# A change to a kernel

A Trainium2 kernel in raw Bass for eight cores. Each change is traced through the code before it is run; then its result is given, and at the end why.

## The inputs

From the reference program:

~~~python
D_MODEL = 1024
BATCH = 8
SEQ = 2048
DEPTH = 4
DEC_BATCH = 128
DEC_SEQ = 8
D_A = D_MODEL // 2
D_B = D_MODEL // 2
CONV_A = 31
CONV_B = 3
D_IN_EVEN = 2 * D_A + 3 * D_B
D_C = D_MODEL
C_HEADS = 8
C_HEAD_DIM = D_C // C_HEADS
CHUNK = 128
D_FF = 4 * D_MODEL
N_EVEN = (DEPTH + 1) // 2
N_ODD = DEPTH // 2
N_MOD = 6
EPS = 1e-6
def setup_inputs(seed: int = 0) -> dict:
    key = jax.random.key(seed)
    ks = iter(list(jax.random.split(key, 32)))
    def nrm(shape, scale):
        return jax.random.normal(next(ks), shape, jnp.float32) * scale
    d = D_MODEL
    return {
        'x_prompt': nrm((BATCH, SEQ, d), 1.0),
        'x_sample': nrm((DEC_BATCH, DEC_SEQ, d), 1.0),
        'state_conv_a': nrm((N_EVEN, DEC_BATCH, CONV_A - 1, D_A), 0.5),
        'state_conv_b': nrm((N_EVEN, DEC_BATCH, CONV_B - 1, D_B), 0.5),
        'c_prompt': nrm((BATCH, d), 1.0),
        'c_sample': nrm((DEC_BATCH, d), 1.0),
        'w_in_ab': nrm((N_EVEN, d, D_IN_EVEN), d ** -0.5),
        'conv_a_w': nrm((N_EVEN, CONV_A, D_A), CONV_A ** -0.5),
        'conv_a_b': nrm((N_EVEN, D_A), 0.02),
        'ln_a_g': 1.0 + nrm((N_EVEN, D_A), 0.02),
        'ln_a_b': nrm((N_EVEN, D_A), 0.02),
        'conv_b_w': nrm((N_EVEN, CONV_B, D_B), CONV_B ** -0.5),
        'w_out_ab': nrm((N_EVEN, D_A + D_B, d), (D_A + D_B) ** -0.5),
        'w_in_c': nrm((N_ODD, d, 2 * D_C), d ** -0.5),
        'b_in_c': nrm((N_ODD, 2 * D_C), 0.02),
        'ln_v_g': 1.0 + nrm((N_ODD, D_C), 0.02),
        'ln_v_b': nrm((N_ODD, D_C), 0.02),
        'w_s': nrm((N_ODD, C_HEADS, CHUNK, CHUNK), CHUNK ** -0.5),
        'b_s': 1.0 + nrm((N_ODD, C_HEADS, CHUNK), 0.02),
        'w_out_c': nrm((N_ODD, D_C, d), D_C ** -0.5),
        'w_ada': nrm((DEPTH, d, N_MOD * d), 0.3 * d ** -0.5),
        'b_ada': nrm((DEPTH, N_MOD * d), 0.05),
        'norm_g': 1.0 + nrm((DEPTH, 2, d), 0.02),
        'w_ff1': nrm((DEPTH, d, D_FF), d ** -0.5),
        'w_ff2': nrm((DEPTH, D_FF, d), D_FF ** -0.5),
        'final_g': 1.0 + nrm((d,), 0.02),
    }
~~~

## The kernel

This version passes the check below. Parts that the changes do not touch are left out, as marked.

~~~python
import numpy as np
from contextlib import ExitStack
import concourse.bass as bass
import concourse.mybir as mybir
from concourse.bass_utils import run_bass_kernel_spmd
F32 = mybir.dt.float32
BF16 = mybir.dt.bfloat16
AF = mybir.ActivationFunctionType
ALU = mybir.AluOpType
D = 1024
KC = 8
SEQ = 2048
NS = 16
DSQ = 8
NSAMP = NS * DSQ
DEPTH = 4
EPS = 1e-6
NCORES = 8
NE = 2
NO = 2
NBLK = 2
PB = SEQ // NBLK
NT = (NSAMP + PB, PB)
TB = NT[0]
SEG = (((0, 384), (384, 384), (768, 384)), ((0, 512), (512, 512)))
LAST = (2, 1)
NB = 5
NRING = 5
NSQ = 3
LAG = 4
R_NG = 0
R_FG = 64
R_BADA = 72
R_CAB = 264
R_LAG = 272
R_LAB = 280
R_CBW = 288
R_BU = 312
R_LVG = 328
R_LVB = 344
NCOL = 360
class Signals:
    def __init__(self, nc, stack, known):
        self.nc, self.stack, self.known = nc, stack, known
        self.sems, self.count, self.value = {}, {}, {}
    def sem(self, name):
        if name not in self.sems:
            self.sems[name] = self.stack.enter_context(self.nc.semaphore(name))
        return self.sems[name]
    def inc(self, name, *key, by=1):
        self.count[name] = self.count.get(name, 0) + by
        self.value[(name,) + key] = self.count[name]
        return self.sem(name), by
    def at(self, name, *key):
        return self.sem(name), (1 if self.known is None else self.known[(name,) + key])
class Banks:
    def __init__(self, sig, tiles, ring):
        self.sig, self.tiles, self.ring = sig, tiles, ring
        self.n, self.held = 0, [None] * len(tiles)
    def fill(self, *key):
        bank = self.n % self.ring
        before, self.held[bank] = self.held[bank], key
        self.n += 1
        self.sig.value[("bank",) + key] = bank
        known = self.sig.known
        free = None if before is None else (("any",) if known is None else known[("drain",) + before])
        return self.tiles[bank], free and self.sig.at(*free), self.sig.inc("full%d" % bank, *key)
    def read(self, *key):
        bank = 0 if self.sig.known is None else self.sig.known[("bank",) + key]
        return self.tiles[bank], self.sig.at("full%d" % bank, *key)
    def take(self, *key):
        bank = self.n % self.ring
        before, self.held[bank] = self.held[bank], key
        self.n += 1
        self.sig.value[("bank",) + key] = bank
        known = self.sig.known
        free = None if before is None else (("any",) if known is None else known[("drain",) + before])
        return self.tiles[bank], free and self.sig.at(*free)
    def taken(self, *key):
        return self.tiles[0 if self.sig.known is None else self.sig.known[("bank",) + key]]
    def drain(self, key, signal):
        self.sig.value[("drain",) + key] = signal
        return self.read(*key)
    def full(self, *key):
        return self.read(*key)[1]
def segs(b):
    return range(len(SEG[b]))
def span(b, s):
    return SEG[b][s]
def samp(b, s):
    return b == 0 and s == 0
def pspan(b, s):
    o, n = SEG[b][s]
    if samp(b, s):
        o, n = o + NSAMP, n - NSAMP
    return o, n, o - (NSAMP if b == 0 else 0)
def tiles_of(b):
    return NT[b] // 128
def seg_of(b, ti):
    return ti * 128 // SEG[b][0][1]
def f2_order(b):
    return [(g, s) for g in range(6) for s in segs(b)] + [(g, s) for s in segs(b) for g in (6, 7)]
def f1_order(b):
    return [(oc, s) for s in segs(b) for oc in range(8)] + [(oc, s) for oc in range(8, 32) for s in segs(b)]
def ahead(b, l, i):
    if b > 0 or l < DEPTH - 1 or i not in (3, 4, 5, 6, 12, 13, 14, 15):
        return ()
    return [(i // 12, 2 * (i % 9 - 3) + d) for d in range(2)]
def pieces(b, s):
    rows = [(q, "p", lo, min(lo + 352, PB + 28)) for lo in range(0, PB + 28, 352) for q in range(4)]
    if b == 0:
        rows += [(q, "s", lo, lo + 288) for lo in (0, 288) for q in range(4)]
    n = -(-len(rows) // len(segs(b)))
    return [(i,) + rows[i] for i in range(n * s, min(n * s + n, len(rows)))]
def by_act(i):
    return i % 5 in (0, 2, 4)
def ug_order(b):
    return [(j, s) for j in range(8) for s in segs(b)]
def weight_tasks():
    out = [("ada", 0, g) for g in range(4)]
    for b in range(NBLK):
        for l in range(DEPTH):
            first = b == 0 and l == 0
            if l % 2 == 0:
                out += [("ea", b, l, g) for g in range(2)]
                if first:
                    out += [("ada", 0, 4), ("ada", 0, 5)]
                out.append(("eb", b, l, 0))
                if first:
                    out += [("ada", 0, 6), ("ada", 0, 7)]
                out.append(("eb", b, l, 1))
                if first:
                    out += [("ada", 0, 8), ("ada", 0, 9)]
                out.append(("eb", b, l, 2))
                if first:
                    out += [("ada", 0, 10), ("ada", 0, 11)]
            else:
                out += [("ov", b, l, g) for g in range(2)] + [("ou", b, l, g) for g in range(2)]
            out += [("out", b, l, g) for g in range(2)]
            more = b == 0 and l + 1 < DEPTH
            out += [("f1", b, l, 0), ("f1", b, l, 1)]
            if more:
                out += [("ada", l + 1, 0), ("ada", l + 1, 1)]
            for g in range(2, 8):
                out.append(("f1", b, l, g))
                if more:
                    out.append(("ada", l + 1, g))
            for g in range(8):
                out.append(("f2", b, l, g))
                if more and g < 4:
                    out.append(("ada", l + 1, 8 + g))
                if b == 0 and l == DEPTH - 1 and g in (0, 4):
                    out += [("xb", g // 4, 0), ("xb", g // 4, 1)]
    return out
def emit(nc, stack, known):
    def din(name, shape):
        return nc.dram_tensor(name, list(shape), F32, kind="ExternalInput").ap()
    def dout(name, shape):
        return nc.dram_tensor(name, list(shape), F32, kind="ExternalOutput").ap()
    x_in = [din("x_b%d" % b, [128, KC, NT[b]]) for b in range(NBLK)]
    sa = din("sa", [NE, 128, 4, 30 * NS])
    sb = din("sb", [NE, 128, 4, 2 * NS])
# ... lines 163 to 182 left out
    inc, at = sig.inc, sig.at
    ps = Banks(sig, [stack.enter_context(nc.psum_tensor("ps%d" % i, [128, 512], F32)) for i in range(8)], NRING)
    top = {"at": (nc.sbuf_base + 31) // 32 * 32}
    def place(name, shape, dt):
        n = int(np.prod(shape)) * (4 if dt == F32 else 2)
        off = top["at"]
        top["at"] = off + (n + 31) // 32 * 32
        return nc.alloc_sbuf_tensor_at(name, [128] + list(shape), dt, offset=off)
    identb = place("identb", (128,), BF16)
    onesM = place("onesM", (128,), BF16)
# ... lines 193 to 201 left out
    wsT = place("wsT", (8, 128), BF16)
# ... lines 203 to 243 left out
    vraw = [place("vraw%d" % i, (D,), F32) for i in range(3)]
    vnb = place("vnb", (9, D), BF16)
    stat = place("stat", (9, 16), F32)
    vrs = place("vrs", (9, 4), F32)
    lng = place("lng", (D,), F32)
    lnb = place("lnb", (D,), F32)
    vo = place("vo", (D,), F32)
    C = place("C", (8, 128), F32)
# ... lines 252 to 256 left out
    W = weight_tasks()
    order = {t: i for i, t in enumerate(W)}
    def wslot(*t):
        i = order[t]
        return {"f2": ring32, "xb": ringx}.get(t[0], ring8)[i % NB]
    def wfull(*t):
        return at("wfull%d" % (order[t] % NB), *t)
    def col(r):
        return colT[:, r:r + 1]
    def msc(l, m, k):
        r = l * 48 + m * 8 + k
        return modsP[:, r:r + 1]
    def ms16(l, m, k0, n):
        a = modsS[l % 2][:, m * 8 + k0:m * 8 + k0 + n, :]
        return a.unsqueeze(2).to_broadcast([128, n, DSQ, NS])
    def mixed(l):
        return mo if l % 2 == 0 else mod_
    def prog_pe(pe):
        sqn = {"n": 0}
        def next_sq():
            sqn["n"] += 1
            return sqs[(sqn["n"] - 1) % NSQ]
        def stat_mm(b, ni, s, k):
            o, n = span(b, s)
            slot = next_sq()
            if k == 0:
                if ni % 4 == 1:
                    pe.wait_ge(*at("var", b, ni // 2, s))
                elif ni > 0:
                    pe.wait_ge(*at("lnr", b, ni - 1, s))
            pe.wait_ge(*at("sq", b, ni, s, k))
            pe.matmul(ps.tiles[NRING + s][:, 0:n], onesM[:, :], slot[:, 0:n], start=(k == 0), stop=(k == KC - 1)).then_inc(
                *inc("sqfree", b, ni, s, k))
        def ahead_mm(s, k):
            slot = next_sq()
            if k == 0:
                t, free = ps.take("xsum", s)
                if free:
                    pe.wait_ge(*free)
            else:
                t = ps.taken("xsum", s)
            pe.wait_ge(*at("sq", 1, 0, s, k))
            pe.matmul(t[:, :], onesM[:, :], slot[:, :], start=(k == 0), stop=(k == KC - 1)).then_inc(
                *inc("sqfree", 1, 0, s, k))
        def ada(l, g):
            pe.wait_ge(*wfull("ada", l, g))
            wt = wslot("ada", l, g)
            t, free, full = ps.fill("ada", l, g)
            if free:
                pe.wait_ge(*free)
            for k in range(KC):
                for q in range(4):
                    mm = pe.matmul(t[32 * q:32 * q + 32, 0:128], cT[:, k, :], wt[:, k, q * 128:(q + 1) * 128],
                                   start=(k == 0), stop=(k == KC - 1))
            mm.then_inc(*full)
# ... lines 312 to 324 left out
        def out_proj(b, l):
            src = mixed(l)
            for s in segs(b):
                for g in range(2):
                    if s == 0:
                        pe.wait_ge(*wfull("out", b, l, g))
                    for oc in range(4):
                        if g == 0 and oc == 0:
                            for k in range(KC):
                                pe.wait_ge(*at("mo" if l % 2 == 0 and k < 4 else "mo2", b, l, s, k))
                        gemm(b, wslot("out", b, l, g), oc, s, ("out", b, l, s, 4 * g + oc), src)
                        i = 8 * s + 4 * g + oc - 2
                        if i >= 0:
                            stat_mm(b, 2 * l + 1, i // 8, i % 8)
# ... lines 339 to 375 left out
        def squares_sum(b, l, j):
            for s in segs(b):
                o, n = span(b, s)
                slot = next_sq()
                if j == 0:
                    pe.wait_ge(*at("lnr", *((b, 2 * l) if (b, l) != (1, 0) else (0, 2 * DEPTH)), s))
                pe.wait_ge(*at("sq", b, ("ln", l), s, j))
                pe.matmul(ps.tiles[NRING + s][:, 0:n], onesM[:, :], slot[:, 0:n], start=(j == 0), stop=(j == 3)).then_inc(
                    *inc("sqfree", b, ("ln", l), s, j))
        def means(b, l):
            for s in segs(b):
                o, n = span(b, s)
                t, free, full = ps.fill("m1", b, l, s)
                if free:
                    pe.wait_ge(*free)
                for j in range(4):
                    pe.wait_ge(*at("accb", b, l, s, j))
                    mm = pe.matmul(t[:, 0:n], onesM[:, :], mo[:, j, o:o + n], start=(j == 0), stop=(j == 3))
                mm.then_inc(*full)
        def gated(b, l, q, stack=None):
            wt = wslot("eb", b, l, q // 4)
            if q % 4 == 0:
                pe.wait_ge(*wfull("eb", b, l, q // 4))
            for s in segs(b):
                gemm(b, wt, q % 4, s, (("bx", "bc", "bb")[q % 3], b, l, q // 3, s), h)
                if stack is not None:
                    stacks(b, l, stack, s)
# ... lines 403 to 414 left out
                            stat_mm(*((b, 2 * l, LAST[b]) if (b, l) != (1, 0) else (0, 2 * DEPTH, LAST[0])), KC - 1)
            if first:
                ada(0, 4)
                ada(0, 5)
            for j in range(4):
                gated(b, l, 2 * j, stack=j)
                if j > 0:
                    squares_sum(b, l, j - 1)
                gated(b, l, 2 * j + 1)
                conv(b, l, j)
                if first:
                    ada(0, 6 + j)
            gated(b, l, 8)
            squares_sum(b, l, 3)
            means(b, l)
            for q in range(9, 12):
                gated(b, l, q)
            if first:
                ada(0, 10)
                ada(0, 11)
            out_proj(b, l)
        def odd(b, l):
            per = SEG[b][0][1] // 128
            for ti in range(tiles_of(b)):
                s = seg_of(b, ti)
                for g in range(2):
                    if ti == 0:
                        pe.wait_ge(*wfull("ov", b, l, g))
                    wt = wslot("ov", b, l, g)
                    t, free, full = ps.fill("ov", b, l, ti, g)
                    if free:
                        pe.wait_ge(*free)
                    for k in range(KC):
                        if ti % per == 0 and g == 0:
                            pe.wait_ge(*at("h", b, 2 * l, s, k))
                            if samp(b, s) and k % 4 == 0:
                                pe.wait_ge(*at("hs", 2 * l, k // 4))
                        mm = pe.matmul(t[:, :], h[:, k, ti * 128:(ti + 1) * 128], wt[:, k, :],
                                       start=(k == 0), stop=(k == KC - 1))
                    mm.then_inc(*full)
                    if ti == 0 and g == 1:
                        stat_mm(b, 2 * l, LAST[b], KC - 1)
            pe.wait_ge(*at("wsT", b, l))
            for hh in range(2):
                t, free, full = ps.fill("rows", b, l, hh)
                if free:
                    pe.wait_ge(*free)
                pe.matmul(t[:, :], onesM[:, :], wsT[:, 4 * hh:4 * hh + 4, :].rearrange("p a b -> p (a b)"),
                          start=True, stop=True).then_inc(*full)
            ug_ = ug_order(b)
            for i, (j, s) in enumerate(ug_):
                if j % 4 == 0 and s == 0:
                    pe.wait_ge(*wfull("ou", b, l, j // 4))
                gemm(b, wslot("ou", b, l, j // 4), j % 4, s, ("ou", b, l, s, j), h)
                if i >= LAG:
                    gate(b, l, *ug_[i - LAG])
            for j, s in ug_[len(ug_) - LAG:]:
                gate(b, l, j, s)
            out_proj(b, l)
        def gate(b, l, j, s):
            o, n = span(b, s)
            t, free, full = ps.fill("gate", b, l, s, j)
            if free:
                pe.wait_ge(*free)
            for c in range(n // 128):
                ti = o // 128 + c
                if j == 0:
                    pe.wait_ge(*at("vnb", b, l, ti))
                rhs = wsTs[:, j, :] if b == 0 and ti == 0 else wsT[:, j, :]
                mm = pe.matmul(t[:, c * 128:(c + 1) * 128], vnb[:, ti, j * 128:(j + 1) * 128], rhs, start=True, stop=True)
            mm.then_inc(*full)
        def ffn(b, l):
# ... lines 487 to 535 left out
    def prog_act(act):
        sqn = {"n": 0, "keys": []}
        def next_sq(*key):
            i = sqn["n"]
            sqn["n"] += 1
            sqn["keys"].append(key)
            if i >= NSQ:
                act.wait_ge(*at("sqfree", *sqn["keys"][i - NSQ]))
            return sqs[i % NSQ]
        def square(b, ni, s, k):
            o, n = span(b, s)
            slot = next_sq(b, ni, s, k)
            if ni > 0:
                act.wait_ge(*at("x", b, ni, s, k))
            act.activation(out=slot[:, 0:n], in_=x[:, k, o:o + n], func=AF.Square).then_inc(*inc("sq", b, ni, s, k))
        def rsqrt(b, ni, s):
            o, n = span(b, s)
            act.wait_ge(*at("sqfree", b, ni, s, KC - 1))
            act.activation(out=rs[:, o:o + n], in_=ps.tiles[NRING + s][:, 0:n], func=AF.Ln, bias=EPS).then_inc(
                *inc("lnr", b, ni, s))
            act.wait_ge(*at("lnr", b, ni, s))
            act.activation(out=rs[:, o:o + n], in_=rs[:, o:o + n], func=AF.Exp, scale=-0.5).then_inc(
                *inc("rs", b, ni, s))
        def ahead_square(s, k):
            slot = next_sq(1, 0, s, k)
            act.wait_ge(*wfull("xb", s, k // 4))
            act.activation(out=slot[:, :], in_=wslot("xb", s, k // 4)[:, k % 4, :], func=AF.Square).then_inc(
                *inc("sq", 1, 0, s, k))
        def ahead_rsqrt(s):
            o, n = span(1, s)
            t = ps.taken("xsum", s)
            sig.value[("drain", "xsum", s)] = ("lnx", s)
            act.wait_ge(*at("sqfree", 1, 0, s, KC - 1))
            act.activation(out=rs[:, o:o + n], in_=t[:, 0:n], func=AF.Ln, bias=EPS).then_inc(*inc("lnx", s))
            act.wait_ge(*at("lnx", s))
            act.activation(out=rs[:, o:o + n], in_=rs[:, o:o + n], func=AF.Exp, scale=-0.5).then_inc(
                *inc("rs", 1, 0, s))
        def shift(b, ni, s, k0, k1):
            po, pn, q = pspan(b, s)
            for k in range(k0, k1):
                act.wait_ge(*at("nt", b, ni, s, k))
                act.activation(out=h[:, k, po:po + pn], in_=tmpn[k % 2][:, 0:pn], func=AF.Identity,
                               bias=msc(ni // 2, 3 * (ni % 2), k)).then_inc(*inc("h", b, ni, s, k))
        def out_squares(b, l):
            ni = 2 * l + 1
            for s in segs(b):
                for k in range(KC):
                    square(b, ni, s, k)
                    if s > 0 and k == 1:
                        rsqrt(b, ni, s - 1)
                    if s > 0 and 2 <= k < 6:
                        shift(b, ni, s - 1, 2 * k - 4, 2 * k - 2)
        def conv_tail(b, l, j):
            for s in segs(b):
                o, n = span(b, s)
                bias = col(R_CAB + (l // 2) * 4 + j)
                t, full = ps.drain(("conv", b, l, j, s), ("sq", b, ("ln", l), s, j))
                act.wait_ge(*full)
                act.wait_ge(*at("acc", b, l, s, j))
                act.activation(out=mo[:, j, o:o + n], in_=t[:, 0:n], func=AF.Identity, bias=bias).then_inc(
                    *inc("accb", b, l, s, j))
                slot = next_sq(b, ("ln", l), s, j)
                act.activation(out=slot[:, 0:n], in_=t[:, 0:n], func=AF.Square, bias=bias).then_inc(
                    *inc("sq", b, ("ln", l), s, j))
        def keep_x(b, l, j, s):
            o, n = span(b, s)
            if j == 0:
                act.wait_ge(*at("a", b, l, LAST[b], 3))
            else:
                act.wait_ge(*at("bxm", b, l, j - 1, s))
            t, full = ps.drain(("bx", b, l, j, s), ("bxc", b, l, j, s))
            act.wait_ge(*full)
            act.copy(out=tmpw[s][:, 0:n], in_=t[:, 0:n]).then_inc(*inc("bxc", b, l, j, s))
        def tap0(b, l, j, s):
            w0 = col(R_CBW + (l // 2) * 12 + j)
            po, pn, q = pspan(b, s)
            act.wait_ge(*at("bxm", b, l, j, s))
            if j > 0:
                act.wait_ge(*at("mo2", b, l, s, 4 + j - 1))
            if samp(b, s):
                act.activation(out=cb[:, 0:NSAMP], in_=bxs[:, j, 0:NSAMP], func=AF.Copy, scale=w0)
            act.activation(out=cb[:, po:po + pn], in_=bxe[:, q:q + pn], func=AF.Copy, scale=w0).then_inc(
                *inc("tap0", b, l, j, s))
        def stacked(b, l, j, s):
            for i, q, kind, lo, hi in pieces(b, s):
                if by_act(i):
                    t, full = ps.drain(("stack", b, l, j, i), ("sta", b, l, j, i))
                    act.wait_ge(*full)
                    act.copy(out=(stk if kind == "p" else stks)[:, q, lo:hi], in_=t[:, 0:hi - lo]).then_inc(
                        *inc("sta", b, l, j, i))
        def silu(b, l, s):
            e = l // 2
            o, n = span(b, s)
            for j in range(4):
                act.wait_ge(*at("lnt", b, l, s, j))
                act.activation(out=mo[:, j, o:o + n], in_=acc[:, j, o:o + n], func=AF.Silu,
                               bias=col(R_LAB + e * 4 + j), scale=col(R_LAG + e * 4 + j)).then_inc(
                    *inc("mo", b, l, s, j))
        def even(b, l):
            i, keys = 0, []
            for s in segs(b):
                o, n = span(b, s)
                for j in range(4):
# ... lines 639 to 646 left out
                    if (b, l) == (1, 0):
                        if s == 0 and j == 0:
                            rsqrt(0, 2 * DEPTH, LAST[0])
                        continue
                    if s == 0 and j == 0:
                        rsqrt(b, 2 * l, LAST[b])
                        shift(b, 2 * l, LAST[b], 0, 4)
                    if s == 0 and j == 1:
# ... lines 655 to 676 left out
            for s in segs(b):
                o, n = span(b, s)
                t, full = ps.drain(("m1", b, l, s), ("mean", b, l, s))
                act.wait_ge(*full)
                act.activation(out=mean[:, o:o + n], in_=t[:, 0:n], func=AF.Copy, scale=2.0).then_inc(*inc("mean", b, l, s))
            for s in segs(b):
                keep_x(b, l, 3, s)
            for s in segs(b):
                o, n = span(b, s)
                act.wait_ge(*at("var", b, l, s))
                act.activation(out=rstd[:, o:o + n], in_=rstd[:, o:o + n], func=AF.Ln, bias=EPS).then_inc(
                    *inc("lnv", b, l, s))
                act.wait_ge(*at("lnv", b, l, s))
                act.activation(out=rstd[:, o:o + n], in_=rstd[:, o:o + n], func=AF.Exp, scale=-0.5).then_inc(
                    *inc("rstd", b, l, s))
            for s in segs(b):
                tap0(b, l, 3, s)
            silu(b, l, 0)
            for s in range(1, len(segs(b))):
                silu(b, l, s)
            out_squares(b, l)
        def v_normal(b, l, ti):
            act.wait_ge(*at("vstat", b, l, ti))
            act.activation(out=vnb[:, ti, :], in_=vraw[ti % 3][:, :], func=AF.Identity, scale=vrs[:, ti, 1:2],
                           bias=vrs[:, ti, 2:3]).then_inc(*inc("vnb", b, l, ti))
        def odd(b, l):
            o_ = l // 2
            i = 0
            for ti in range(tiles_of(b)):
                for g in range(2):
                    act.wait_ge(*at("vb", b, l, ti, g))
                    half = vraw[ti % 3][:, g * 512:(g + 1) * 512]
                    act.activation(out=half, in_=half, func=AF.Gelu_apprx_tanh).then_inc(*inc("vg", b, l, ti, g))
                    if i == 1:
                        rsqrt(b, 2 * l, LAST[b])
                    if 2 <= i < 4:
                        shift(b, 2 * l, LAST[b], 4 * i - 8, 4 * i - 4)
                    i += 1
                if ti >= 2:
                    v_normal(b, l, ti - 2)
            v_normal(b, l, tiles_of(b) - 2)
            v_normal(b, l, tiles_of(b) - 1)
            ug_ = ug_order(b)
            for i, (j, s) in enumerate(ug_):
                o, n = span(b, s)
                if i >= 6:
                    pj, ps_ = ug_[i - 6]
                    act.wait_ge(*at("mo2", b, l, ps_, pj))
                t, full = ps.drain(("ou", b, l, s, j), ("u", b, l, s, j))
                act.wait_ge(*full)
                act.activation(out=ug[i % 6][:, 0:n], in_=t[:, 0:n], func=AF.Gelu_apprx_tanh,
                               bias=col(R_BU + o_ * 8 + j)).then_inc(*inc("u", b, l, s, j))
            out_squares(b, l)
        def ffn(b, l):
            ks = f1_order(b)
            for i, (oc, s) in enumerate(ks):
                o, n = span(b, s)
                if i >= 3:
                    act.wait_ge(*at("f", b, l, *ks[i - 3]))
                t, full = ps.drain(("f1", b, l, oc, s), ("rl", b, l, oc, s))
                act.wait_ge(*full)
                act.activation(out=tmpw[i % 3][:, 0:n], in_=t[:, 0:n], func=AF.Relu).then_inc(*inc("rl", b, l, oc, s))
                if i == 1:
                    rsqrt(b, 2 * l + 1, LAST[b])
                if 2 <= i < 4:
                    shift(b, 2 * l + 1, LAST[b], 4 * i - 8, 4 * i - 4)
            ni = 2 * l + 2
            for i, (g, s) in enumerate(f2_order(b)):
# ... lines 745 to 754 left out
                if s > 0 and g == 6:
                    rsqrt(b, ni, s - 1)
                    if l + 1 < DEPTH:
                        shift(b, ni, s - 1, 0, KC)
# ... lines 759 to 761 left out
        for s in segs(0):
# ... lines 763 to 765 left out
            if s < LAST[0]:
                rsqrt(0, 0, s)
                shift(0, 0, s, 0, KC)
        for b in range(NBLK):
# ... lines 770 to 776 left out
    def prog_dve(dve):
        nsteps = {"keys": []}
        def ada(l, g):
            t, full = ps.drain(("ada", l, g), ("modt", l, g))
            dve.wait_ge(*full)
            if (l, g) != (0, 0):
                dve.wait_ge(*at("mods", *((l, g - 1) if g else (l - 1, 11))))
            dve.transpose(out=mt[:, :, :].rearrange("p a b -> p (a b)"), in_=t[:, 0:128]).then_inc(*inc("modt", l, g))
            dve.wait_ge(*at("modt", l, g))
            r0 = g * 4
            bias = colT[:, R_BADA + l * 48 + r0:R_BADA + l * 48 + r0 + 4]
            dve.tensor_tensor(out=modsP[:, l * 48 + r0:l * 48 + r0 + 4], in0=mt[:, :, 0], in1=bias, op=ALU.add)
            dve.tensor_tensor(out=modsS[l % 2][:, r0:r0 + 4, :], in0=mt[:, :, 1:17],
                              in1=bias.unsqueeze(2).to_broadcast([128, 4, NS]), op=ALU.add).then_inc(*inc("mods", l, g))
            if g in (3, 9):
                w = g // 6
                dve.wait_ge(*at("mods", l, g))
                r0 = 8 + 24 * w
                gain = colT[:, R_NG + l * 16 + w * 8:R_NG + l * 16 + w * 8 + 8]
                sc = modsP[:, l * 48 + r0:l * 48 + r0 + 8]
                dve.scalar_tensor_tensor(out=sc, in0=sc, scalar=1.0, in1=gain, op0=ALU.add, op1=ALU.mult)
                sc = modsS[l % 2][:, r0:r0 + 8, :]
                dve.scalar_tensor_tensor(out=sc, in0=sc, scalar=1.0, in1=gain.unsqueeze(2).to_broadcast([128, 8, NS]),
                                         op0=ALU.add, op1=ALU.mult).then_inc(*inc("modsready", l, w))
        def scale(b, ni, s, k0, k1):
            l, w = ni // 2, ni % 2
# ... lines 803 to 808 left out
            for k in range(k0, k1):
# ... lines 810 to 816 left out
                if samp(b, s) and k % 4 == 3:
# ... lines 818 to 826 left out
                    dve.tensor_tensor(out=h[:, 4 * hf:4 * hf + 4, 0:NSAMP].rearrange("p k (a b) -> p k a b", b=NS),
                                      in0=t4, in1=ms16(l, 3 * w, 4 * hf, 4), op=ALU.add).then_inc(*inc("hs", ni, hf))
        def residual(b, l, ni, m_g, s, k, key):
            o, n = span(b, s)
# ... lines 831 to 841 left out
            dve.scalar_tensor_tensor(out=x[:, k, po:po + pn], in0=t[:, po - o:n], scalar=msc(l, m_g, k),
                                     in1=x[:, k, po:po + pn], op0=ALU.mult, op1=ALU.add).then_inc(*inc("x", b, ni, s, k))
        def out_residual(b, l):
            ni = 2 * l + 1
            for s in segs(b):
                for k in range(KC):
                    residual(b, l, ni, 2, s, k, ("out", b, l, s, k))
                    if s > 0 and 2 <= k < 6:
                        scale(b, ni, s - 1, 2 * k - 4, 2 * k - 2)
        def conv_add(b, l, j):
            for s in segs(b):
                o, n = span(b, s)
                t, full = ps.read("conv", b, l, j, s)
                dve.wait_ge(*full)
                dve.tensor_scalar(out=acc[:, j, o:o + n], in0=t[:, 0:n], scalar1=col(R_CAB + (l // 2) * 4 + j),
                                  scalar2=None, op0=ALU.add).then_inc(*inc("acc", b, l, s, j))
        def tap_weights(b, l):
            dve.tensor_tensor(out=w4[:, :, :], in0=quarter[:, :].unsqueeze(1).to_broadcast([128, 128, 32]),
                              in1=cwb[:, l // 2, :].unsqueeze(2).to_broadcast([128, 128, 32]), op=ALU.mult).then_inc(
                *inc("w4", b, l))
        def stacked(b, l, j, s):
            for i, q, kind, lo, hi in pieces(b, s):
                if not by_act(i):
                    t, full = ps.drain(("stack", b, l, j, i), ("std", b, l, j, i))
                    dve.wait_ge(*full)
                    dve.tensor_copy(out=(stk if kind == "p" else stks)[:, q, lo:hi], in_=t[:, 0:hi - lo]).then_inc(
                        *inc("std", b, l, j, i))
        def taps(b, l, j, s):
# ... lines 870 to 875 left out
            dve.scalar_tensor_tensor(out=cb[:, po:po + pn], in0=bxe[:, q + 1:q + 1 + pn], scalar=w1,
                                     in1=cb[:, po:po + pn], op0=ALU.mult, op1=ALU.add).then_inc(*inc("cb1", b, l, j, s))
            dve.wait_ge(*at("cb1", b, l, j, s))
            if samp(b, s):
                dve.scalar_tensor_tensor(out=cb[:, 0:NSAMP], in0=bxs[:, j, 2 * NS:2 * NS + NSAMP], scalar=w2,
                                         in1=cb[:, 0:NSAMP], op0=ALU.mult, op1=ALU.add)
            dve.scalar_tensor_tensor(out=cb[:, po:po + pn], in0=bxe[:, q + 2:q + 2 + pn], scalar=w2,
                                     in1=cb[:, po:po + pn], op0=ALU.mult, op1=ALU.add).then_inc(*inc("cb2", b, l, j, s))
        def short_conv(b, l, j, s):
            e = l // 2
# ... lines 886 to 905 left out
        def gate_b(b, l, j, s):
            o, n = span(b, s)
            t, full = ps.drain(("bb", b, l, j, s), ("mo2", b, l, s, 4 + j))
            dve.wait_ge(*full)
            dve.wait_ge(*at("cb2", b, l, j, s))
            dve.tensor_tensor(out=mo[:, 4 + j, o:o + n], in0=t[:, 0:n], in1=cb[:, o:o + n], op=ALU.mult).then_inc(
                *inc("mo2", b, l, s, 4 + j))
        def ln_apply(b, l, s):
            o, n = span(b, s)
            dve.wait_ge(*at("rstd", b, l, s))
            for j in range(4):
                dve.wait_ge(*at("lnd", b, l, s, j))
                dve.tensor_tensor(out=acc[:, j, o:o + n], in0=acc[:, j, o:o + n], in1=rstd[:, o:o + n],
                                  op=ALU.mult).then_inc(*inc("lnt", b, l, s, j))
        def even(b, l):
# ... lines 921 to 988 left out
            for s in segs(b):
# ... lines 990 to 995 left out
                dve.wait_ge(*at("sqfree", b, ("ln", l), s, 3))
                dve.scalar_tensor_tensor(out=v, in0=ps.tiles[NRING + s][:, 0:n], scalar=2.0, in1=v, op0=ALU.mult,
                                         op1=ALU.add).then_inc(*inc("var", b, l, s))
            for s in segs(b):
                short_conv(b, l, 3, s)
            ln_apply(b, l, 0)
            for s in segs(b):
                gate_b(b, l, 3, s)
            if first:
                ada(0, 10)
                ada(0, 11)
            for s in range(1, len(segs(b))):
                ln_apply(b, l, s)
            out_residual(b, l)
        def v_stat(b, l, ti):
            vr = vraw[ti % 3]
            dve.wait_ge(*at("vg", b, l, ti, 1))
            dve.bn_stats(out=stat[:, ti, 0:6], in_=vr[:, 0:512])
            dve.bn_stats(out=stat[:, ti, 6:12], in_=vr[:, 512:1024]).then_inc(*inc("vst", b, l, ti))
            dve.wait_ge(*at("vst", b, l, ti))
            dve.bn_aggr(out=stat[:, ti, 12:14], in_=stat[:, ti, 0:12]).then_inc(*inc("vvar", b, l, ti))
        def v_out(b, l, ti):
            dve.wait_ge(*at("vstat", b, l, ti))
            dve.wait_ge(*at("oddc", b, l))
            dve.tensor_scalar(out=vo[:, :], in0=vraw[ti % 3][:, :], scalar1=stat[:, ti, 12:13], scalar2=vrs[:, ti, 1:2],
                              op0=ALU.subtract, op1=ALU.mult).then_inc(*inc("vo", b, l, 0))
            dve.wait_ge(*at("vo", b, l, 0))
            dve.tensor_tensor(out=vo[:, :], in0=vo[:, :], in1=lng[:, :], op=ALU.mult).then_inc(*inc("vo", b, l, 1))
            dve.wait_ge(*at("vo", b, l, 1))
            dve.tensor_tensor(out=vo[:, :], in0=vo[:, :], in1=lnb[:, :], op=ALU.add).then_inc(*inc("vo", b, l, 2))
        def odd(b, l):
            o_ = l // 2
            dve.wait_ge(*at("bvb", b, l))
            i = 0
            for ti in range(tiles_of(b)):
                if ti >= 3:
                    dve.wait_ge(*at("vnb", b, l, ti - 3))
                for g in range(2):
                    t, full = ps.drain(("ov", b, l, ti, g), ("vb", b, l, ti, g))
                    dve.wait_ge(*full)
                    dve.tensor_tensor(out=vraw[ti % 3][:, g * 512:(g + 1) * 512], in0=t[:, :],
                                      in1=bvb[:, g * 512:(g + 1) * 512], op=ALU.add).then_inc(*inc("vb", b, l, ti, g))
                    if 2 <= i < 4:
                        scale(b, 2 * l, LAST[b], 4 * i - 8, 4 * i - 4)
                    i += 1
                if ti >= 1:
                    v_stat(b, l, ti - 1)
                if b == 0 and ti == 2:
                    v_out(b, l, 0)
            v_stat(b, l, tiles_of(b) - 1)
            if b == NBLK - 1:
                v_out(b, l, tiles_of(b) - 1)
            for hh in range(2):
                t, full = ps.drain(("rows", b, l, hh), ("C", b, l, hh))
                dve.wait_ge(*full)
                if hh == 0:
                    dve.wait_ge(*at("oddc", b, l))
                for q in range(4):
                    j = 4 * hh + q
                    op = dve.scalar_tensor_tensor(out=C[:, j, :], in0=t[:, q * 128:(q + 1) * 128],
                                                  scalar=col(R_LVB + o_ * 8 + j), in1=C[:, j, :], op0=ALU.mult, op1=ALU.add)
                op.then_inc(*inc("C", b, l, hh))
            for i, (j, s) in enumerate(ug_order(b)):
                o, n = span(b, s)
                po, pn, q = pspan(b, s)
                tb = tmpn[i % 2]
                g_ = col(R_LVG + o_ * 8 + j)
                t, full = ps.drain(("gate", b, l, s, j), ("gt", b, l, s, j))
                dve.wait_ge(*full)
                if j % 4 == 0 and s == 0:
                    dve.wait_ge(*at("C", b, l, j // 4))
                if samp(b, s):
                    dve.scalar_tensor_tensor(out=tb[:, 0:NSAMP].rearrange("p (a b) -> p a b", b=NS),
                                             in0=t[:, 0:NSAMP].rearrange("p (a b) -> p a b", b=NS), scalar=g_,
                                             in1=C[:, j, 0:DSQ].unsqueeze(2).to_broadcast([128, DSQ, NS]),
                                             op0=ALU.mult, op1=ALU.add)
                dve.scalar_tensor_tensor(out=tb[:, po - o:n].rearrange("p (a b) -> p a b", b=128),
                                         in0=t[:, po - o:n].rearrange("p (a b) -> p a b", b=128), scalar=g_,
                                         in1=C[:, j, :].unsqueeze(1).to_broadcast([128, pn // 128, 128]),
                                         op0=ALU.mult, op1=ALU.add).then_inc(*inc("gt", b, l, s, j))
                dve.wait_ge(*at("gt", b, l, s, j))
                dve.wait_ge(*at("u", b, l, s, j))
                dve.tensor_tensor(out=mod_[:, j, o:o + n], in0=tb[:, 0:n], in1=ug[i % 6][:, 0:n], op=ALU.mult).then_inc(
                    *inc("mo2", b, l, s, j))
            out_residual(b, l)
# ... lines 1081 to 1112 left out
        def final(b, s):
            o, n = span(b, s)
            dve.wait_ge(*at("rs", b, 2 * DEPTH, s))
            for k in range(KC):
                op = dve.scalar_tensor_tensor(out=x[:, k, o:o + n], in0=x[:, k, o:o + n], scalar=col(R_FG + k),
                                              in1=rs[:, o:o + n], op0=ALU.mult, op1=ALU.mult)
            op.then_inc(*inc("yx", b, s))
# ... lines 1120 to 1127 left out
        for i in range(3):
            dve.tensor_tensor(out=quarter[:, :], in0=quarter[:, :] if i else identb[:, 0:32],
                              in1=identb[:, 32 * i + 32:32 * i + 64], op=ALU.add).then_inc(*inc("quarter", i))
            dve.wait_ge(*at("quarter", i))
        for g in range(4):
# ... lines 1133 to 1143 left out
    def prog_pool(pool):
        RELEASED = {"ada": lambda l, g: ("ada", l, g),
# ... lines 1146 to 1152 left out
        def source(t):
            if t[0] == "ada":
                return w_ada[t[1], t[2]]
            b, l, g = t[1:]
            return {"ea": lambda: w_even[l // 2, g], "eb": lambda: w_even[l // 2, 2 + g],
                    "ov": lambda: w_odd[l // 2, g], "ou": lambda: w_odd[l // 2, 2 + g],
                    "out": lambda: w_even[l // 2, 5 + g] if l % 2 == 0 else w_odd[l // 2, 4 + g],
                    "f1": lambda: w_ff[l, g], "f2": lambda: w_ff[l, 8 + g]}[t[0]]()
# ... lines 1161 to 1175 left out
        def mixing_weights(b, l):
            if (b, l) != (0, 1):
                pool.wait_ge(*ps.full("gate", *((b, l - 2) if l > 1 else (b - 1, 3)),
                                      LAST[b if l > 1 else b - 1], 7))
            pool.dma_start(out=wsT[:, :, :], in_=ws[l // 2, 0]).then_inc(*inc("wsload", b, l, by=16))
            if b == 0:
                pool.dma_start(out=wsTs[:, :, :], in_=ws[l // 2, 1]).then_inc(*inc("wsload", b, l, by=16))
        def mask(b, l):
            pool.wait_ge(*at("wsload", b, l))
            for t in (wsT, wsTs) if b == 0 else (wsT,):
                op = pool.affine_select(out=t[:, :, :], in_=t[:, :, :], pattern=[[0, 8], [1, 128]],
                                        compare_op=ALU.is_ge, fill=0.0, base=0, channel_multiplier=-1)
            op.then_inc(*inc("wsT", b, l))
        def centre(b, l):
            for s in segs(b):
                o, n = span(b, s)
                pool.wait_ge(*at("mean", b, l, s))
                pool.wait_ge(*at("acc", b, l, s, 3))
                for j in range(4):
                    pool.tensor_tensor(out=acc[:, j, o:o + n], in0=acc[:, j, o:o + n], in1=mean[:, o:o + n],
                                       op=ALU.subtract).then_inc(*inc("lnd", b, l, s, j))
        def v_rstd(b, l, ti):
            pool.wait_ge(*at("vvar", b, l, ti))
            pool.tensor_scalar(out=vrs[:, ti, 0:1], in0=stat[:, ti, 13:14], scalar1=EPS, scalar2=None,
                               op0=ALU.add).then_inc(*inc("ve", b, l, ti))
            pool.wait_ge(*at("ve", b, l, ti))
            pool.tensor_tensor(out=vrs[:, ti, 1:2], in0=vrs[:, ti, 0:1], in1=mhalf[:, :], op=ALU.pow).then_inc(
                *inc("vp", b, l, ti))
            pool.wait_ge(*at("vp", b, l, ti))
            pool.tensor_tensor(out=vrs[:, ti, 3:4], in0=vrs[:, ti, 1:2], in1=stat[:, ti, 12:13], op=ALU.mult).then_inc(
                *inc("vm", b, l, ti))
            pool.wait_ge(*at("vm", b, l, ti))
            pool.tensor_tensor(out=vrs[:, ti, 2:3], in0=zero[:, :], in1=vrs[:, ti, 3:4], op=ALU.subtract).then_inc(
                *inc("vstat", b, l, ti))
        def load_x(s):
            o, n = span(0, s)
            pool.dma_start(out=x[:, :, o:o + n], in_=x_in[0][:, :, o:o + n]).then_inc(*inc("xfirst%d" % s, 0, by=16))
# ... lines 1213 to 1243 left out
    def prog_sp(sp):
# ... lines 1245 to 1247 left out
        for b in range(NBLK):
# ... lines 1249 to 1257 left out
            for l in range(DEPTH):
# ... lines 1259 to 1280 left out
                else:
                    o_ = l // 2
                    sp.wait_ge(*at("rs", b, 2 * l, LAST[b]))
                    for dst, src in ((lng[:, :], lvg), (lnb[:, :], lvb),
                                     (C[:, :, :].rearrange("p a b -> p (a b)"), bs)):
                        sp.dma_start(out=dst, in_=src[o_:o_ + 1, :].partition_broadcast(128)).then_inc(
                            *inc("oddc", b, l, by=16))
                    sp.wait_ge(*at("vo", b, l, 2))
                    sp.dma_start(out=(cv_s if b == 0 else cv_p)[o_], in_=vo[:, :]).then_inc(*inc("cv", b, l, by=16))
            for s in segs(b):
                o, n = span(b, s)
# ... lines 1292 to 1300 left out
        for s in segs(NBLK - 1):
            sp.wait_ge(*at("ydone%d" % s, NBLK - 1))
    block = stack.enter_context(nc.Block())
    block.tensor(prog_pe)
# ... lines 1305 to 1309 left out
def build_program():
    known = None
    for _ in range(2):
        nc = bass.Bass("TRN2", target_bir_lowering=False)
        stack = ExitStack()
        known = emit(nc, stack, known)
        stack.close()
    return nc
_CACHE = {}
def _get_prog():
    if "nc" not in _CACHE:
        _CACHE["nc"] = build_program()
    return _CACHE["nc"]
def by_channel(a):
    a = np.asarray(a, dtype=np.float32)
    a = np.moveaxis(a.reshape(a.shape[:-1] + (a.shape[-1] // 128, 128)), (-1, -2), (0, 1))
    return np.ascontiguousarray(a)
def columns(a):
    return np.asarray(a, dtype=np.float32).reshape(-1, 128).T
def blocks(w, groups):
    w = np.asarray(w, dtype=np.float32).reshape(8, 128, -1, 128)
    return np.stack([np.ascontiguousarray(w[:, :, g, :].transpose(1, 0, 2, 3)).reshape(128, 4096) for g in groups])
# ... lines 1332 to 1375 left out
def by_token(a):
    a = np.asarray(a)
    return a.transpose(2, 1, 0).reshape(a.shape[2], -1)
# ... lines 1379 to 1392 left out
def kernel(**inputs):
    nc = _get_prog()
    res = run_bass_kernel_spmd(nc, make_in_maps(inputs), core_ids=list(range(NCORES)))
    return gather(res.results)
~~~

## The check

Each version is built for the chip and then run in the instruction-level simulator with its race detector on. The run must end, and the outputs must be finite and agree with the reference within bounds. A version can fail by a data race, a semaphore race, a deadlock, NaN or inf, wrong values, a read of memory that it has not written, or a refusal by the build. The simulator fills memory that was never written with NaN and refuses most reads of bytes that still belong to an earlier tile.

## Change 1, to the kernel above

~~~diff
--- before.py
+++ after.py
@@ -115,7 +115,7 @@
 def by_act(i):
     return i % 5 in (0, 2, 4)
 def ug_order(b):
-    return [(j, s) for j in range(8) for s in segs(b)]
+    return [(j, s) for s in segs(b) for j in range(8)]
 def weight_tasks():
     out = [("ada", 0, g) for g in range(4)]
     for b in range(NBLK):
@@ -433,6 +433,14 @@
                 ada(0, 10)
                 ada(0, 11)
             out_proj(b, l)
+        def rows(b, l):
+            pe.wait_ge(*at("wsT", b, l))
+            for hh in range(2):
+                t, free, full = ps.fill("rows", b, l, hh)
+                if free:
+                    pe.wait_ge(*free)
+                pe.matmul(t[:, :], onesM[:, :], wsT[:, 4 * hh:4 * hh + 4, :].rearrange("p a b -> p (a b)"),
+                          start=True, stop=True).then_inc(*full)
         def odd(b, l):
             per = SEG[b][0][1] // 128
             for ti in range(tiles_of(b)):
@@ -452,15 +460,10 @@
                         mm = pe.matmul(t[:, :], h[:, k, ti * 128:(ti + 1) * 128], wt[:, k, :],
                                        start=(k == 0), stop=(k == KC - 1))
                     mm.then_inc(*full)
-                    if ti == 0 and g == 1:
+                    if ti == 0 and g == 0:
                         stat_mm(b, 2 * l, LAST[b], KC - 1)
-            pe.wait_ge(*at("wsT", b, l))
-            for hh in range(2):
-                t, free, full = ps.fill("rows", b, l, hh)
-                if free:
-                    pe.wait_ge(*free)
-                pe.matmul(t[:, :], onesM[:, :], wsT[:, 4 * hh:4 * hh + 4, :].rearrange("p a b -> p (a b)"),
-                          start=True, stop=True).then_inc(*full)
+                if ti == tiles_of(b) - 2:
+                    rows(b, l)
             ug_ = ug_order(b)
             for i, (j, s) in enumerate(ug_):
                 if j % 4 == 0 and s == 0:
@@ -702,13 +705,12 @@
         def odd(b, l):
             o_ = l // 2
             i = 0
+            rsqrt(b, 2 * l, LAST[b])
             for ti in range(tiles_of(b)):
                 for g in range(2):
                     act.wait_ge(*at("vb", b, l, ti, g))
                     half = vraw[ti % 3][:, g * 512:(g + 1) * 512]
                     act.activation(out=half, in_=half, func=AF.Gelu_apprx_tanh).then_inc(*inc("vg", b, l, ti, g))
-                    if i == 1:
-                        rsqrt(b, 2 * l, LAST[b])
                     if 2 <= i < 4:
                         shift(b, 2 * l, LAST[b], 4 * i - 8, 4 * i - 4)
                     i += 1
@@ -1014,15 +1016,28 @@
             dve.bn_stats(out=stat[:, ti, 6:12], in_=vr[:, 512:1024]).then_inc(*inc("vst", b, l, ti))
             dve.wait_ge(*at("vst", b, l, ti))
             dve.bn_aggr(out=stat[:, ti, 12:14], in_=stat[:, ti, 0:12]).then_inc(*inc("vvar", b, l, ti))
-        def v_out(b, l, ti):
-            dve.wait_ge(*at("vstat", b, l, ti))
-            dve.wait_ge(*at("oddc", b, l))
-            dve.tensor_scalar(out=vo[:, :], in0=vraw[ti % 3][:, :], scalar1=stat[:, ti, 12:13], scalar2=vrs[:, ti, 1:2],
-                              op0=ALU.subtract, op1=ALU.mult).then_inc(*inc("vo", b, l, 0))
-            dve.wait_ge(*at("vo", b, l, 0))
-            dve.tensor_tensor(out=vo[:, :], in0=vo[:, :], in1=lng[:, :], op=ALU.mult).then_inc(*inc("vo", b, l, 1))
-            dve.wait_ge(*at("vo", b, l, 1))
-            dve.tensor_tensor(out=vo[:, :], in0=vo[:, :], in1=lnb[:, :], op=ALU.add).then_inc(*inc("vo", b, l, 2))
+        def v_out(b, l, ti, step):
+            if step == 0:
+                dve.wait_ge(*at("vstat", b, l, ti))
+                dve.wait_ge(*at("oddc", b, l))
+                dve.tensor_scalar(out=vo[:, :], in0=vraw[ti % 3][:, :], scalar1=stat[:, ti, 12:13],
+                                  scalar2=vrs[:, ti, 1:2], op0=ALU.subtract, op1=ALU.mult).then_inc(*inc("vo", b, l, 0))
+            else:
+                dve.wait_ge(*at("vo", b, l, step - 1))
+                dve.tensor_tensor(out=vo[:, :], in0=vo[:, :], in1=(lng, lnb)[step - 1][:, :],
+                                  op=(ALU.mult, ALU.add)[step - 1]).then_inc(*inc("vo", b, l, step))
+        def c_rows(b, l):
+            o_ = l // 2
+            for hh in range(2):
+                t, full = ps.drain(("rows", b, l, hh), ("C", b, l, hh))
+                dve.wait_ge(*full)
+                if hh == 0:
+                    dve.wait_ge(*at("oddc", b, l))
+                for q in range(4):
+                    j = 4 * hh + q
+                    op = dve.scalar_tensor_tensor(out=C[:, j, :], in0=t[:, q * 128:(q + 1) * 128],
+                                                  scalar=col(R_LVB + o_ * 8 + j), in1=C[:, j, :], op0=ALU.mult, op1=ALU.add)
+                op.then_inc(*inc("C", b, l, hh))
         def odd(b, l):
             o_ = l // 2
             dve.wait_ge(*at("bvb", b, l))
@@ -1030,6 +1045,8 @@
             for ti in range(tiles_of(b)):
                 if ti >= 3:
                     dve.wait_ge(*at("vnb", b, l, ti - 3))
+                if (b, ti) == (0, 3):
+                    dve.wait_ge(*at("vo", b, l, 0))
                 for g in range(2):
                     t, full = ps.drain(("ov", b, l, ti, g), ("vb", b, l, ti, g))
                     dve.wait_ge(*full)
@@ -1041,21 +1058,13 @@
                 if ti >= 1:
                     v_stat(b, l, ti - 1)
                 if b == 0 and ti == 2:
-                    v_out(b, l, 0)
+                    v_out(b, l, 0, 0)
+                if ti == tiles_of(b) - 1:
+                    c_rows(b, l)
             v_stat(b, l, tiles_of(b) - 1)
-            if b == NBLK - 1:
-                v_out(b, l, tiles_of(b) - 1)
-            for hh in range(2):
-                t, full = ps.drain(("rows", b, l, hh), ("C", b, l, hh))
-                dve.wait_ge(*full)
-                if hh == 0:
-                    dve.wait_ge(*at("oddc", b, l))
-                for q in range(4):
-                    j = 4 * hh + q
-                    op = dve.scalar_tensor_tensor(out=C[:, j, :], in0=t[:, q * 128:(q + 1) * 128],
-                                                  scalar=col(R_LVB + o_ * 8 + j), in1=C[:, j, :], op0=ALU.mult, op1=ALU.add)
-                op.then_inc(*inc("C", b, l, hh))
             for i, (j, s) in enumerate(ug_order(b)):
+                if i in (1, 4, 7) and (b, i) != (0, 1):
+                    v_out(b, l, tiles_of(b) - 1, i // 3)
                 o, n = span(b, s)
                 po, pn, q = pspan(b, s)
                 tb = tmpn[i % 2]
~~~

### Trace

1. The diff, hunk by hunk.
 - `ug_order`: segment becomes the outer loop and `j` the inner. It drives PE `ou`/`gate` fills, ACT `ug[i % 6]`, DVE `tmpn[i % 2]`, and the `u`, `gt`, `mo2` signals.
 - PE: the `rows` fills move from after all `ov` tiles to after tile T-2, and `stat_mm(b, 2l, LAST, 7)` moves from after `ov(0,1)` to after `ov(0,0)`.
 - ACT: `rsqrt(b, 2l, LAST)` moves ahead of the first `vb` wait.
 - DVE: `v_out` is split into three steps (`vo`, `lng`, `lnb`), and `c_rows` moves inside the tile loop.
 - DVE: a wait on `vo` 0 is added at tile 3 of block 0, and steps run at `i in (1, 4, 7)`.

2. `ug_order` on PE. For b=0 the 24 entries are (0..7,s0), (0..7,s1), (0..7,s2).
 - Weights: `if j % 4 == 0 and s == 0` fires at i=0 and i=4, before the first use of each `ou` group, and later segments reuse the same slots.
 - Could a slot be overwritten too early? The release table is left out. The last use of group g is still (4g+3, LAST), as under the old order, so a release keyed on that pair still covers every reader. Group 0's last use moves from i=11 to i=19, which only delays a later load.
 - Could that delay hold up Pool work needed by the gates? Under the old order gates 0..2 already needed `vnb` for all nine tiles before `ou` i=11. So Pool must finish every `v_rstd` before waiting on an `ou` 0 release. The later release adds no such cycle.

3. Gate inputs. `if j == 0: pe.wait_ge(*at("vnb", b, l, ti))` now runs at gate 0 for tiles 0..2, gate 8 for 3..5 and gate 16 for 6..8. Each segment's j=1..7 follow its j=0 on PE, so every `vnb` read is covered. `mixing_weights` waits on gate (LAST, 7), which is still the last reader of `wsT`.

4. ACT and DVE under the new order.
 - ACT at i=6 waits on `mo2` of `ug_[0]` before rewriting `ug[0]`, and at i=23 on entry 17; both sides index the same list.
 - DVE waits on `C` 0 at i=0 and `C` 1 at i=4, before the first read of `C[:, 0]` and `C[:, 4]`.
 - `out_proj` waits on all eight `mo2` keys per segment. `mo2` has one incrementing engine here, and its values are recorded in emission order, so the s=0 thresholds are simply lower now.

5. The `rows` fills and the ring of five. Number block 0's fills locally from 0.
 - Tiles 0..7 take 0..15, `rows` takes 16 and 17, `ov(8,0)` and `ov(8,1)` take 18 and 19, and `ou` starts at 20.
 - Fill 18 needs the drain of 13, which is `ov(6,1)`; fill 19 needs 14, `ov(7,0)`; fill 20 needs 15. All are `vb` signals ahead of `c_rows` on DVE.
 - Fills 21 and 22 need `C` 0 and `C` 1. DVE drains 18 and 19 and then runs `c_rows`, whose inputs 16 and 17 are already issued.
 - Is there a cycle through `vnb`? At ti=8 DVE waits on `vnb(5)`. `v_stat(5)` ran at ti=6, and ACT issues `v_normal(5)` after `vg(7,1)`, which needs only `vb(7,1)`. There is none.
 - Block 1 puts `rows` after tile 6 at 14 and 15, and `ov(7,*)` at 16 and 17 wait for 11 and 12, also `vb`.

6. The earlier `wsT` wait. PE now needs `wsT` before `ov(T-1)`.
 - If Pool ran `mask` only after `v_rstd(T-1)`, or behind a load that waits for `ov(T-1)`, this would hang.
 - The Pool calling order is left out. `mask` itself waits only on `wsload`, whose gate dependency belongs to an earlier odd layer. The printed lines show no cycle, though this stays a risk.

7. The moved statistics. PE now issues `ov(0,0)`, then `stat_mm`, which waits on `sq(b,2l,LAST,7)`.
 - That square must come from ACT before `odd`, since neither version's ACT `odd` issues it and the old `rsqrt` already depended on it. ACT then waits on `sqfree` from this matmul. `ov(0,0)` needs `h` of segment 0, shifted in the ffn (`if s > 0 and g == 6` feeds s-1). No loop.
 - Moving `rsqrt` drops two `vb` waits before `rs` is overwritten. Could DVE's previous `scale` still read `rs[LAST]`? In ACT's ffn, `shift(b, 2l+1, LAST, ...)` waits on `nt` for all eight k. Also `square` waits on `x(b, ni, s, k)` from later DVE work. The body of `scale` is partly left out, but those two waits follow it. LAST holds no sample columns.
 - The statistics bank is `NRING + LAST`, 7 or 6, outside the ring, and `lnr` still guards the next group. DVE scales and ACT shifts remain at i=2 and 3, after `rs`.

8. The SP effect. `rs` arrives earlier, so the DMAs into `lng`, `lnb` and `C` start earlier. Their old readers include the previous odd layer's `vo` steps, `c_rows` and `gt` operations. SP itself passed `vo` 2 of that layer, and this `rs` follows a whole later norm chain. All DVE readers wait for the full `oddc` count, 48 per layer.

9. `v_out`, block 0. Step 0 at ti=2 reads `vraw[0]`; tile 3 writes `vraw[0]`.
 - The old version had an implicit wait on `vo` 0 inside `v_out`. The new `if (b, ti) == (0, 3)` wait restores it before `vb(3,0)`, beside the `vnb(0)` wait that covers ACT.
 - i=1 is skipped; i=4 gives step 1 after a wait on `vo` 0, and i=7 gives step 2 after `vo` 1. Both read-after-write pairs on `vo` are semaphore-ordered.

10. `v_out`, block 1. i=1, 4, 7 give i//3 = 0, 1, 2 with ti=7.
 - Step 0 reads `vraw[1]`, `stat[:,7]` and `vrs[:,7]` after `vstat(7)`. No tile follows in the layer, so no printed line overwrites them. ACT's `v_normal(7)` only reads `vraw[1]`.
 - `vo` is stored by SP after `vo` 2, and SP's wait has a producer at i=7 that needs nothing later from SP. The guard between a store and the next layer's step 0 is not in the printed lines; step 0 keeps its distance of a whole even layer.

11. `c_rows`. Operands match the removed block: one PSUM input, `C` in SBUF, and a column scalar. `oddc` is waited on before the first read of `C`, and the `C` signals precede both waits in the gate loop. Removing the old block loses no wait.

12. Weighing. No printed line yields a race, wrong value or cycle. The riskiest new access is tile 3's write into `vraw[0]` after the split, closed by the `vo` 0 wait. The remaining doubt is Pool's position of `mask` against the earlier `rows`, which would be a hang. The forecast is a pass.

Verdict before the run: it passes the check (chance of passing: 84 in 100).

### Result

The version passed the check.

## Why change 1 passed

A near version failed with a data race:

~~~text
RaceCondition: Single-core race (core 0)
WRITE(vraw0_105) without proper synchronization with prior op READ(vraw0_105) which is DVE instruction #516, but this WRITE is only synchronized with DVE instructions through #514.
Prior Instruction I-28542 : DVE TensorScalarPtr out=[dt.float32@vo_113_set:[[1024, 128], [1, 1024]]] in=[dt.float32@vraw0_105_set:[[1024, 128], [1, 1024]], dt.float32@stat_109_set+12:[[144, 128], [1, 1]], dt.float32@vrs_110_set+1:[[36, 128], [1, 1]]] op0=AluOpType.subtract reverse0=False op1=AluOpType.mult reverse1=False apply_transpose=False is_tensor_scalar_addr=False is_scalar_tensor_tensor=False is_tensor_tensor_scan=False negate_second_output=False  update:S[vo]++1
[cut]
~~~

From that version to this one:

~~~diff
--- before.py
+++ after.py
@@ -1046,4 +1046,6 @@
                 if ti >= 3:
                     dve.wait_ge(*at("vnb", b, l, ti - 3))
+                if (b, ti) == (0, 3):
+                    dve.wait_ge(*at("vo", b, l, 0))
                 for g in range(2):
                     t, full = ps.drain(("ov", b, l, ti, g), ("vb", b, l, ti, g))
~~~

The split of `v_out` is where it could most easily have broken. In block 0, step 0 reads `vraw[0]` at tile 2, and tile 3 writes `vraw[0]` again, since 3 % 3 = 0. The old `v_out` followed that read at once with `dve.wait_ge(*at("vo", b, l, 0))`, so the wait stood before tile 3. The split moves that wait to gate iteration 4, after the tile loop. `vnb(0)` orders ACT's read and, through `vstat(0)`, the reads in `v_stat(0)`, but not step 0's read.

The new line `if (b, ti) == (0, 3): dve.wait_ge(*at("vo", b, l, 0))` puts the order back.

The near version lacks only this test and its wait. Its message names DVE #516, a TensorScalarPtr reading `vraw0`, `stat+12` and `vrs+1`: step 0 of tile 0. The later write was ordered only through #514. The printed part of the message does not name the writer or the layer. By the code, the first write of `vraw[0]` after that read is the `vb` add of tile 3, also on DVE.

The deciding rule is the race detector's, as the message and the code show it: a DVE write needs a wait or an explicit drain after an earlier DVE read of the same bytes. The Trainium skill's VectorE page measures same-engine read-after-write; this write-after-read was not run on a chip.

In block 1 no tile follows step 0 within the layer.

The trace in hindsight. The forecast was right. Step 9 decided it and names the very line that the near version lacks. A slip: step 4 says "the s=0 thresholds are simply lower now". Within a layer, (j, 0) in block 0 moves from position 3j + 1 to j + 1, so j = 0 keeps its threshold; nothing depended on this.

Steps 2, 6 and 7 rest partly on left-out lines: the release table, Pool's calling order and the squares of the last segment. Step 10 leans on "a whole even layer" of distance for the reuse of `vo`, which is not an order. The pass settles these doubts for the simulator only, including the feared hang at `mask`.

To carry over. When a routine with internal waits is split and its later steps are delayed, list which later writes those waits also ordered, and check that a wait on the first step's read still precedes the rewrite of its rotating buffer.
